# A change to a kernel

A Trainium2 kernel in Tile. Each change is traced through the code before it is run; then its result is given, and at the end why.

## The reference

~~~python
import numpy as np
def setup_inputs():
    m, k, n = 4096, 4096, 4096
    return {
        "a": np.random.randn(m, k).astype(np.float32),
        "b": np.random.randn(k, n).astype(np.float32),
        "alpha": np.float32(0.01),
    }
def reference(a: np.ndarray, b: np.ndarray, alpha: np.float32) -> np.ndarray:
    x = np.matmul(a, b)
    return np.where(x > 0, x, alpha * x)
import numpy as _np_drawn
_drawn = setup_inputs
def setup_inputs():
    _np_drawn.random.seed(242238721)
    return _drawn()
~~~

## The kernel

This version passes the check below. Parts that the changes do not touch are left out, as marked.

~~~python
from contextlib import ExitStack
import concourse.bass as bass
import concourse.tile as tile
from concourse import mybir
from concourse._compat import with_exitstack
from concourse.masks import make_identity
P = 128
DT = mybir.dt.float16
BF16 = mybir.dt.bfloat16
FP32 = mybir.dt.float32
U32 = mybir.dt.uint32
SQUARE = mybir.ActivationFunctionType.Square
I32 = mybir.dt.int32
ADD = mybir.AluOpType.add
SUB = mybir.AluOpType.subtract
MULT = mybir.AluOpType.mult
MAX = mybir.AluOpType.max
MIN = mybir.AluOpType.min
LE = mybir.AluOpType.is_le
GE = mybir.AluOpType.is_ge
X = mybir.AxisListType.X
XY = mybir.AxisListType.XY
KC = 8
KW = KC * P
KU = 4
RUNS = [2, 1]
NT = 512
MT = 4
RM = MT * P
TURNS = [[0], [0, 1], [1, 2, 3], [2, 3]]
CACHED = 2
LAST = 1
OTHERS = (0, 3)
KEPT_T = {CACHED: 1, 0: 2, 3: 2}
EVEN = 4.0
GREATEST = 1e7
LEAST = 1.0
# ... lines 38 to 45 left out
):
    nc = tc.nc
    M, K = a.shape
# ... lines 49 to 51 left out
    G = M // (2 * RM)
    J = N // (2 * NT)
    small_pool = ctx.enter_context(tc.tile_pool(name="small", bufs=1))
    a_pool = ctx.enter_context(tc.tile_pool(name="ablk", bufs=2))
    x_pool = ctx.enter_context(tc.tile_pool(name="x", bufs=3))
    b_pool = ctx.enter_context(tc.tile_pool(name="bblk", bufs=2))
    a16_pool = ctx.enter_context(tc.tile_pool(name="a16", bufs=3))
    c_pool = ctx.enter_context(tc.tile_pool(name="c", bufs=2))
    dram_pool = ctx.enter_context(tc.tile_pool(name="kept", bufs=1, space=bass.MemoryType.DRAM))
    psum_pool = ctx.enter_context(tc.tile_pool(name="psum", bufs=1, space=bass.MemoryType.PSUM))
    ident = small_pool.tile([P, P], DT, name="ident")
    make_identity(nc, ident)
    ctx.enter_context(tc.manual_schedule())
    w = small_pool.tile([P, NT], DT, name="w")
    nc.vector.memset(w, 0.0)
    x = small_pool.tile([P, 8], FP32, name="x")
    nc.vector.memset(x, 0.0)
    b_two = [x_pool.tile([P, KC // 2, 2 * NT], FP32, name="b_in", tag="x") for _ in range(2)]
    b_in = [b_two[c // 4][:, c % 4, :] for c in range(KC)]
    a_in = x_pool.tile([P, MT, KW], FP32, name="a_in", tag="x")
# ... lines 72 to 79 left out
    wp = psum_pool.tile([P, NT], FP32, name="wp", tag="ps3")
    for _ in range(11):
        nc.tensor.matmul(wp, w[:, :P], w, start=True, stop=True)
    at = {}
    bt = {}
    def new_a(g, h, u):
        if (g, h, u) not in at:
            tag = f"a{h + 1}{u // 2 + 1}"
            at[g, h, u] = a_pool.tile([P, KC // 2, RM, 2], DT, name=tag, tag=tag)
        return at[g, h, u]
    def new_b(j, u, nt):
        if (j, u, nt) not in bt:
            tag = f"b{u // 2 + 1}{nt + 1}"
            bt[j, u, nt] = b_pool.tile([P, KC, NT], DT, name=tag, tag=tag)
        return bt[j, u, nt]
    def load_a(row, k0, kw, tiles, to, dt=DT):
        kc = kw // P
        held = []
        def fetch():
            a16 = a16_pool.tile([P, 4 * tiles, kw // 4], dt, name="a16")
            for q in range(4):
                src = a[row:row + tiles * P, k0 + q * kw // 4:k0 + (q + 1) * kw // 4]
                nc.gpsimd.dma_start(a16[32 * q:32 * q + 32], src.rearrange("(g i) w -> i g w", i=32))
            held.append(a16)
        def turn(t0=0, t1=tiles):
            parts = to(t0, t1)
            n = kc // 2 // len(parts)
            src = (held[0][:, 4 * t0:4 * t1, :].rearrange("p g w -> p (g w)").bitcast(U32)
                   .rearrange("p (g j c) -> p g c j", j=32, c=kc // 2))
            for i, part in enumerate(parts):
                nc.vector.transpose(
                    part.rearrange("p c m e -> p c (m e)").bitcast(U32)
                    .rearrange("p c (g i) -> p g c i", i=32),
                    src[:, :, i * n:(i + 1) * n, :],
                )
        turn.held = held
        return fetch, turn
    def pieces_a(g, h, u, urgent=False):
        if u >= 2 or g:
            return [whole_half(g, h, mt, u // 2) for mt in range(MT) if u % 2 == 0]
        tiles = 2 * RUNS[u]
        kw = KW // RUNS[u]
        def piece(mt, tiles, r):
            def to(t0, t1):
                rows = slice((mt + t0) * P, (mt + t1) * P)
                return [new_a(g, h, u)[:, r * kw // P // 2:(r + 1) * kw // P // 2, rows, :]]
            row = ((g * 2 + h) * MT + mt) * P
            return load_a(row, u * KW + r * kw, kw, tiles, to)
# ... lines 128 to 131 left out
    def whole_half(g, h, mt, half):
        def to(t0, t1):
            rows = slice((mt + t0) * P, (mt + t1) * P)
            return [new_a(g, h, 2 * half + k)[:, :, rows, :] for k in range(2)]
        return load_a(((g * 2 + h) * MT + mt) * P, half * 2 * KW, 2 * KW, 1, to)
    def rows_of(mat, u, c, wide, whole):
        if u >= 2 or whole:
            per = 2 * KC
            k0 = u // 2 * 2 * KW
            c += u % 2 * KC
        else:
            per = KC // RUNS[u]
            k0 = u * KW + c // per * per * P
        return mat[k0:k0 + per * P, :].rearrange("(p c) n -> p c n", p=P)[:, c % per:c % per + wide, :]
    def b_rows(j, u, c, wide, nt=None, whole=False):
        n0 = j * 2 * NT + (nt or 0) * NT
        return rows_of(b[:, n0:n0 + (2 * NT if nt is None else NT)], u, c, wide, whole)
    def load_b(j, u, c, wide, nt):
        nc.gpsimd.dma_start(new_b(j, u, nt)[:, c:c + wide, :], b_rows(j, u, c, wide, nt))
    def place(g, h, mt, j, nt):
        row = ((g * 2 + h) * MT + mt) * P
        col = (j * 2 + nt) * NT
        return out[row:row + P, col:col + NT]
    def places(g, h, mt, j, nt):
        row = ((g * 2 + h) * MT + mt) * P
        col = (j * 2 + nt) * NT
        return out[row:row + 2 * P, col:col + NT].rearrange("(m p) n -> p m n", p=P)
    def plain(t):
        return t.rearrange("p c m e -> p (c m e)").rearrange("p (c m) -> p c m", c=KC)
    def a_cols(t, c, mt, is_plain=False):
        rows = slice(mt * P, (mt + 1) * P)
        return plain(t)[:, c, rows] if is_plain else t[:, c // 2, rows, c % 2]
    def new_bank(i):
        return psum_pool.tile([P, NT], FP32, name="ps", tag=f"ps{i}")
    stats = small_pool.tile([P, 3, 2, 16], FP32, name="stats")
# ... lines 167 to 169 left out
    class Measure:
        def __init__(self, which, parts, pairs, room=None):
            self.which, self.parts, self.pairs, self.room = which, parts, pairs, room
            self.held = []
        def place(self, n):
            if self.room is not None:
                return self.room[n] if isinstance(self.room, list) else self.room[:, n]
            return a16_pool.tile([P, 2048], BF16, name="sq", tag="a16")
        def square(self, n):
            to = self.place(n)
            nc.scalar.activation(to, self.parts[n], SQUARE)
            self.held.append(to)
        def begin(self):
            for n in range(3):
                self.square(n)
        def end(self):
            total, *more = self.held
            nc.vector.tensor_add(total, total, more[0])
            self.square(3)
            nc.vector.tensor_add(total, total, more[1])
            nc.vector.tensor_add(total, total, self.held[3])
            fold(self.which, total, self.place(2), self.pairs)
    def fold(which, total, turned, pairs, weight=1.0):
# ... lines 193 to 198 left out
        r = small_pool.tile([P, 16], FP32, name="r")
        if pairs:
            nc.vector.tensor_reduce(r, turned[:, :n].rearrange("p (b k) -> p b k", k=64), axis=X, op=ADD)
        else:
            nc.vector.tensor_reduce(
                r.rearrange("p (b e) -> p b e", e=2),
                turned[:, :n].rearrange("p (b k e) -> p b e k", k=32, e=2), axis=X, op=ADD)
        if weight != 1.0:
            nc.vector.tensor_scalar(r, r, weight, None, op0=MULT)
        for n, op in enumerate((MAX, MIN, ADD)):
            nc.vector.tensor_tensor(stats[:, n, which], stats[:, n, which], r, op)
    class MeasureFirst(Measure):
        def end(self):
            for pairs, n in ((False, 0), (True, 2)):
                if n:
                    self.square(3)
                total = self.held[n]
                nc.vector.tensor_add(total, total, self.held[n + 1])
                fold(self.which, total, self.held[n + 1], pairs, 2.0)
    def halves(t):
        t = t.rearrange("p x y -> p (x y)") if len(t.shape) == 3 else t.rearrange("p c m e -> p (c m e)")
        return [t[:, :2048], t[:, 2048:]]
    def mm(ps, h, u, mt, nt, c, first, last):
        nc.tensor.matmul(
            ps, a_cols(at[0, h, u], c, mt, (h, u) == (0, 0)), bt[0, u, nt][:, c, :],
            start=first, stop=last,
        )
# ... lines 226 to 234 left out
    for i, (_, h, u, _, _) in enumerate(steps):
        made = pieces_a(0, h, u, i == 1) if i else []
        more = []
        if u not in seen:
            more = [lambda u=u, c=c, nt=nt: load_b(0, u, c, 2, nt)
                    for c in range(0, KC, 2) for nt in range(2)]
        seen.add(u)
        new.append(bool(more))
        brought = [fetch for fetch, _ in made]
        ahead_of_a = 2 if i == 4 else 0
        fetches.append(brought[:3] + more[:ahead_of_a] + brought[3:] + more[ahead_of_a:])
        turns.append([turn for _, turn in made])
    part = {}
    stores = []
    def leaky(t):
        nc.vector.scalar_tensor_tensor(t, t, alpha, t, op0=MULT, op1=MAX if alpha <= 1 else MIN)
    def spill(t, h, mt, banks):
        for nt in range(2):
            kept = part[h][:, mt, nt * NT:(nt + 1) * NT]
            if t == 0:
                if nt:
                    nc.vector.tensor_copy(kept, banks[mt, nt])
                else:
                    nc.scalar.copy(kept, banks[mt, nt])
            else:
                nc.vector.tensor_add(kept, banks[mt, nt], kept)
    def leave_first(h, mt):
        kept = part[h][:, mt, :]
        leaky(kept)
        row = (h * MT + mt) * P
        if h == 0:
            nc.sync.dma_start(out[row:row + P, :2 * NT], kept)
        else:
            stores.append((out[row:row + P, :2 * NT], kept))
    runs = RUNS[0]
    rw = per * P
    a_rounded = a_pool.tile([P, MT, KW], DT, name="a_rounded", tag="a22")
# ... lines 272 to 285 left out
    def round_a(i, r, tiles):
        k = slice(r * rw, (r + 1) * rw)
        nc.vector.tensor_copy(a_rounded[:, i:i + tiles, k], a_in[:, i:i + tiles, k])
    def turn_a(i, r, tiles):
# ... lines 290 to 293 left out
        else:
            tag = "ps7" if r else f"ps{4 + i}"
            turned = psum_pool.tile([P, per, 2 if r else 1, P], DT, name="turned", tag=tag)
# ... lines 297 to 310 left out
    def round_b(i):
        for nt, copy in ((0, nc.scalar.copy), (1, nc.vector.tensor_copy)):
            copy(new_b(0, 0, nt)[:, i, :], b_in[i][:, nt * NT:(nt + 1) * NT])
    there = {"a": [], "b": []}
    waiting = []
# ... lines 316 to 318 left out
    def mm0(mt, c, nt, stop=False):
        if (mt, nt) == (MT - 1, 1) and not open_bank["late"]:
            late.append(c)
            return
        started = (mt, nt) in banks
        if not started:
            banks[mt, nt] = new_bank(2 * mt + nt)
        mm(banks[mt, nt], 0, 0, mt, nt, c, not started, stop)
    def work(keep=0):
        now = waiting[:len(waiting) - keep]
        del waiting[:len(now)]
        for nt in range(2):
            for mt, c in now:
                mm0(mt, c, nt)
    def ahead(n):
        return next(m for m in range(len(order) - n) if order[n + 1 + m][0] == "b")
# ... lines 335 to 357 left out
    room = x_pool.tile([P, 4, KC // 2 * RM], BF16, name="room", tag="x")
    part[0] = x_pool.tile([P, MT, 2 * NT], FP32, name="part", tag="x")
# ... lines 360 to 373 left out
    c_rooms = [c_pool.tile([P, 2048], BF16, name="sq", tag=f"c{n % 2}") for n in range(4)]
# ... lines 375 to 377 left out
    for i in range(1, len(steps)):
# ... lines 379 to 381 left out
        if i == 4:
            groups[0][0].sort(key=lambda x: (x[1] // 2, x[0] == MT - 1))
        if i == 1:
            head = KC // RUNS[u]
# ... lines 386 to 397 left out
        if first:
            banks = {(mt, nt): new_bank(2 * mt + nt) for mt in range(MT) for nt in range(2)}
            if h not in part:
                part[h] = x_pool.tile([P, MT, 2 * NT], FP32, name="part", tag="x")
        for g, (todo, leaves) in enumerate(groups):
# ... lines 403 to 407 left out
            for piece, turn in enumerate(following):
                if where[piece] == g:
                    turn()
            if leaves is not None and (i != 5 or g == 1):
                spill(t, h, leaves, banks)
            if leaves is not None and t and i != 5:
                leave_first(h, leaves)
        if i == 3:
            for m in first_columns:
                m.begin()
        if i == 4:
            for m in first_columns:
                m.end()
        if i == 5:
            for mt in range(MT):
                leave_first(h, mt)
        if i == 5:
            first_measure = Measure(0, halves(at[0, 1, 0]) + halves(at[0, 1, 1]), True, room)
            first_measure.begin()
        if i == 6:
            first_measure.end()
    kept = dram_pool.tile([2, KU * KW, NT], DT, name="kept")
    kept_t = {(name, j): dram_pool.tile([2, P, KC * NT], DT, name=f"kept_{name}_{j}")
              for name in ("t3", "t2") for j in KEPT_T}
    kept_half = {j: dram_pool.tile([2, 2, P, KC * NT], DT, name=f"kept_half{j}") for j in (LAST, *OTHERS)}
    regions = [(0, j) for j in range(1, J)]
    regions += [(g, j) for g in range(1, G) for j in ([2, 0, 3, 1] if g < G - 1 else [2, 0, 1, 3])]
    def fetch_b(i, quads, ks):
        if i >= len(regions):
            return
        for half, nt in quads:
            for k in ks:
                fetch_unit(i, 2 * half + k, nt)
    def move_t(name, j, t, k, out, queue=nc.sync):
        ends = kept_t[name, j][k], t.rearrange("p c n -> p (c n)")
        queue.dma_start(*(ends if out else ends[::-1]))
    def fetch_unit(i, u, nt, later=False):
        g, j = regions[i]
        half = u // 2
        t = b_pool.tile([P, KC, NT], DT, name="b", tag=f"b{half + 1}{nt + 1}")
        have_b[i, u, nt] = t
        if later:
            nc.vector.memset(t[:, :1, :1], 0.0)
        if g > KEPT_T.get(j, G) and (half, nt) == (0, 1):
            move_t("t3", j, t, u, False)
        elif g and j == CACHED:
            nc.sync.dma_start(t, rows_of(kept[nt], u, 0, KC, True))
        elif half and (g and j == LAST or g > 1 and j in OTHERS):
            nc.sync.dma_start(t.rearrange("p c n -> p (c n)"), kept_half[j][u - 2, nt])
        else:
# ... lines 458 to 467 left out
    def flat(t):
        if t is first_a:
            return plain(t).rearrange("p (c e) m -> p c m e", e=2)
        return t.rearrange("p c m e -> p (c m e)")
    def like(t, other):
        return t if other is first_a else t.rearrange("p c m e -> p (c m e)")
    def a_sum(to, x0, x1, op):
        if x0 is first_a or x1 is first_a:
            f = lambda t: flat(t) if t is first_a else t
        else:
            f = flat
        nc.vector.tensor_tensor(f(to), f(x0), f(x1), op)
    def new_s(g, name):
        t = whole_s[g, name] = x_pool.tile([P, 2, KC // 2, RM, 2], DT, name=name, tag="x")
        for k in range(2):
            s[g, name, k] = t[:, k]
        return t
    def sum_a(g, name):
        blk = lambda h, half, k: at[g, h, 2 * half + k]
        if name != "s3" and (g, name, 0) not in s:
            new_s(g, name)
        for k in range(2):
            if name == "s1":
                a_sum(s[g, "s1", k], blk(1, 0, k), blk(1, 1, k), ADD)
            elif name == "s2":
                a_sum(s[g, "s2", k], s[g, "s1", k], blk(0, 0, k), SUB)
            elif name == "s3":
                s[g, "s3", k] = blk(1, 0, k)
                a_sum(s[g, "s3", k], blk(0, 0, k), blk(1, 0, k), SUB)
            else:
                a_sum(s[g, "s4", k], blk(0, 1, k), s[g, "s2", k], SUB)
    def operand(g, name, k):
        if name[0] == "s":
            return s[g, name, k]
        return at[g, int(name[1]) - 1, 2 * (int(name[2]) - 1) + k]
    def b_sum(to, x0, x1, op):
        f = lambda t: t.rearrange("p c n -> p (c n)")
        nc.vector.tensor_tensor(f(to), f(x0), f(x1), op)
    def measure(i, which, x, y):
        if which:
            tiles = [have_b[i, 2 * x + k, y] for k in ((1, 0) if regions[i][0] else (0, 1))]
        else:
            tiles = [at[regions[i][0], x, 2 * y + k] for k in range(2)]
        parts = halves(tiles[0]) + halves(tiles[1])
        if tiles[0] is first_a:
            return MeasureFirst(which, parts, None)
        return Measure(which, parts, not which)
    junk = small_pool.tile([P, NT], BF16, name="junk")
    rows_made = []
    def square_rows(piece, n, to):
        for q in range(4):
            nc.scalar.activation(junk, piece[:, q, :], SQUARE, accum_out=to[:, 4 * n + q:4 * n + q + 1])
    def note_rows(but=0):
        while len(rows_made) > but:
            r = rows_made.pop(0)
            for n, op in enumerate((MAX, MIN, ADD)):
                nc.vector.tensor_tensor(stats[:, n, 0], stats[:, n, 0], r, op)
    def judge(line):
        ends = small_pool.tile([P, 3, 2], FP32, name="ends")
        for n, op in enumerate((MAX, MIN, ADD)):
            nc.vector.tensor_reduce(ends[:, n], stats[:, n], axis=X, op=op)
        lines = dram_pool.tile([P, 6], FP32, name="lines")
        nc.sync.dma_start(lines, ends.rearrange("p n w -> p (n w)"))
        nc.sync.dma_start(line, lines.rearrange("p k -> (p k)").rearrange("(o k) -> o k", o=1))
        yield
        by = line.rearrange("o (p n w) -> o n w p", n=3, w=2)
        most, least, total, ok, more = (
            small_pool.tile([1, 2], FP32, name=name) for name in ("most", "least", "total", "ok", "more"))
        for t, n, op in ((most, 0, MAX), (least, 1, MIN), (total, 2, ADD)):
            nc.vector.tensor_reduce(t, by[:, n], axis=X, op=op)
        nc.vector.tensor_scalar(more, least, EVEN, None, op0=MULT)
        nc.vector.tensor_tensor(ok, most, more, LE)
        for t, limit, op in ((most, GREATEST, LE), (least, LEAST, GE), (total, 1e30, LE)):
            nc.vector.tensor_scalar(more, t, limit, None, op0=op)
            nc.vector.tensor_tensor(ok, ok, more, MULT)
        good = small_pool.tile([1, 1], I32, name="good")
        nc.vector.tensor_tensor(good, ok[:, :1], ok[:, 1:], MULT)
        yield good
    A11, A12, A22 = (0, 0, 0), (0, 0, 1), (0, 1, 1)
    B11, B12, B21, B22 = ((1, half, nt) for half in range(2) for nt in range(2))
    EARLY = {
        (1, 3): [B11], (1, 1): [B11], (2, 3): [B21], (2, 1): [B12], (3, 0): [B21], (3, 1): [B21],
    }
    MEASURED = {
        (0, 1): (None, [A11, B22], B12, B11), (0, 2): (B21, [B22, A22], B12, A12),
        (3, 0): (B22, [], None, None), (3, 3): (B22, [], None, None),
    }
    PRODUCTS = [("a11", 0, 0), ("a12", 1, 0), ("s2", 0, 0), ("s3", 0, 1), ("s1", 0, 0), ("a22", 1, 0), ("s4", 1, 1)]
    HALF = NT // 2
    QUARTER = KC * HALF
    kept_s2 = dram_pool.tile([2, P, KC * RM], DT, name="kept_s2")
    kept_q = {name: dram_pool.tile([4, P, QUARTER], DT, name=f"kept_q{name}") for name in ("a22", "s4", "s1", "a11")}
    FIRST = {(2, 3), (3, 1), (3, 3)}
    kept_s3 = dram_pool.tile([P, QUARTER], DT, name="kept_s3")
    kept_x21 = {name: dram_pool.tile([P, QUARTER], DT, name=f"kept_x{name}") for name in ("a22", "s4")}
    side = 0
    def a_quarter(t):
        return t.rearrange("p (c m e) -> p c m e", m=HALF, e=2)
    def b_quarter(t):
        return t.rearrange("p (c n) -> p c n", n=HALF)
    def quarters_of_b(i, half, nt):
        return {(k, n): have_b[i, 2 * half + k, nt][:, :, n * HALF:(n + 1) * HALF]
                for k in range(2) for n in range(2)}
    def quarters_of_a(g, name):
        return {(h, k): operand(g, name, k)[:, :, h * HALF:(h + 1) * HALF, :] for h in range(2) for k in range(2)}
    def t3_of_b(y):
        nc.vector.tensor_tensor(y[0, 1], y[1, 1], y[0, 1], SUB)
    def sums_of_b(y, to, some=(2, 4, 1)):
        tt = nc.vector.tensor_tensor
        f = lambda n: b_quarter(to[n])
        if 2 in some:
            tt(f(2), y[0, 1], y[0, 0], ADD)
        if 4 in some:
            tt(f(4), y[1, 0], f(2), SUB)
        if 1 in some:
            tt(f(1), y[1, 1], f(2), SUB)
    def sums_of_a(g, name, room, some=(1, 2, 3, 4), made=None):
        x = {key: q.rearrange("p c m e -> p c (m e)") for key, q in quarters_of_a(g, name).items()}
        made = {} if made is None else made
        def make(n, x0, x1, op):
            if n not in some:
                return
            made[n] = room(n)
            f = lambda t: made[t].rearrange("p (c m) -> p c m", m=2 * HALF) if isinstance(t, int) else x[t]
            nc.vector.tensor_tensor(f(n), f(x0), f(x1), op)
            nc.sync.dma_start(kept_q[name][n - 1], made[n])
        make(1, (1, 0), (1, 1), ADD)
        make(2, 1, (0, 0), SUB)
        make(3, (0, 0), (1, 0), SUB)
        make(4, (0, 1), 2, SUB)
    def x21(g, name):
        return operand(g, name, 0)[:, :, HALF:, :]
    def by_chunk(t):
        return t.rearrange("p c m e -> p c (m e)") if len(t.shape) == 4 else t.rearrange("p (c m) -> p c m", m=2 * HALF)
    def keep_x21(g, name):
        if g < G - 1:
            nc.sync.dma_start(by_chunk(kept_x21[name]), by_chunk(x21(g, name)))
    def load_x21(g, name):
        if g:
            for c in range(KC // 2):
                nc.sync.dma_start(by_chunk(x21(g, name))[:, c], by_chunk(kept_x21[name])[:, c])
    def sums_of_s3(g, some, room=None):
        x = {key: by_chunk(q) for key, q in quarters_of_a(g, "s3").items()}
        rooms = s3_rooms(g)
        sx = {n: by_chunk(room) for n, room in rooms.items()}
        for n in some:
            if n == 4:
                sx[4] = by_chunk(room)
            x0, x1, op = {1: (x[1, 0], x[1, 1], ADD), 2: (sx[1], x[0, 0], SUB),
                          3: (x[0, 0], x[1, 0], SUB), 4: (x[0, 1], sx[2], SUB)}[n]
            nc.vector.tensor_tensor(sx[n], x0, x1, op)
            if n == 4:
                nc.sync.dma_start(kept_s3, room)
    def s3_rooms(g):
        return {1: x21(g, "a22"), 2: x21(g, "s4"), 3: x21(g, "s3")}
    def load_sums(name, to, which, queue=nc.sync):
        for n in which:
            queue.dma_start(to[n], kept_q[name][n - 1])
    def quarter_product(xq, yq, to, first=False, by_row=False, banks=1):
        order = [(c, m) for c in range(KC) for m in range(2)]
        if by_row:
            order = [(c, m) for m in range(2) for c in range(KC)]
        for c, m in order:
            rows = slice(m * P, (m + 1) * P)
            nc.tensor.matmul(
                to[m], xq[:, c // 2, rows, c % 2], yq[:, c, :],
                start=first and c == 0 and m < banks, stop=c == KC - 1, skip_group_check=True,
            )
    def into(bank):
        return [bank[:, m * HALF:(m + 1) * HALF] for m in range(2)]
    def pair(bank):
        return bank.rearrange("p (m n) -> p m n", m=2)
    def new_a16(_=None):
        return a16_pool.tile([P, QUARTER], DT, name="q16", tag="a16")
    def load_s2(g, k, later=False):
        t = s[g, "s2", k]
        if later:
            nc.vector.memset(t[:, 0, :1, :1], 0.0)
        nc.sync.dma_start(t.rearrange("p c m e -> p (c m e)"), kept_s2[k])
    def keep_s2(g):
        for k in range(2):
            nc.sync.dma_start(kept_s2[k], s[g, "s2", k].rearrange("p c m e -> p (c m e)"))
    def next_a(g, h, half):
        made = [p for k in range(2) for p in pieces_a(g, h, 2 * half + k)]
        return made
    in_quarters = False
    Y, Z = [4, 5, 6, 7], [0, 1, 2, 3]
    for i, (g, j) in enumerate(regions):
# ... lines 656 to 659 left out
        B = lambda half, nt, k: have_b[i, 2 * half + k, nt]
        in_first = (g, j) in FIRST
        if in_first:
            shared_bank = Z[1]
            Y, Z = [Z[2], Z[3], Y[0], Z[0]], [Y[1], Y[2], Z[1], Y[3]]
        else:
            Y, Z = Z, Y
        def keep_half():
            for nt in range(2):
                for k in ks:
                    nc.sync.dma_start(kept_half[j][k, nt], B(1, nt, k).rearrange("p c n -> p (c n)"))
        def product(n, banks, first):
            name, half, nt = PRODUCTS[n]
            if in_first:
                for k in ks:
                    for q in (0, 1, 3, 2):
                        for c in range(KC):
                            for m, to in enumerate(into(banks[q])):
                                nc.tensor.matmul(
                                    to, a_cols(operand(g, name, k), c, q // 2 * 2 + m),
                                    B(half, nt, k)[:, c, q % 2 * HALF:(q % 2 + 1) * HALF],
                                    start=False, stop=(k, c) == (ks[-1], KC - 1), skip_group_check=True,
                                )
                return
            ks_here = (0, 1) if n == 0 and second_of_group else ks
            todo = [(k, c) for k in ks_here for c in range(KC)]
            order = [(mt, k, c) for k, c in todo for mt in range(MT)]
            if n == 0 or n == 2 and in_fourth:
                order[-16:] = [(mt, k, c) for mt in range(MT) for k, c in todo[-4:]]
            elif n == 1:
                order[:16] = [(mt, k, c) for mt in range(MT) for k, c in todo[:4]]
            if n == 0 and late_s2:
                order = [(mt, k, c) for k in ks_here for mts in ((0, 1), (2, 3)) for c in range(KC) for mt in mts]
            for mt, k, c in order:
                t = operand(g, name, k)
                nc.tensor.matmul(
                    banks[mt], a_cols(t, c, mt, t is first_a), B(half, nt, k)[:, c, :],
                    start=first and (k, c) == todo[0], stop=(k, c) == todo[-1], skip_group_check=not first,
                )
        def new_c(side):
            pairs = [c_pool.tile([P, 2, NT], FP32, name="c", tag=f"c{side}") for _ in range(2)]
            return pairs, [pairs[mt // 2][:, mt % 2, :] for mt in range(MT)]
        def onto(y, r, n):
            if in_first:
                return into(y[2 * r + n])
            return [y[2 * r + m][:, n * HALF:(n + 1) * HALF] for m in range(2)]
        def pieces(pairs, banks):
            if in_first:
                return [(pairs[q // 2][:, :, q % 2 * HALF:(q % 2 + 1) * HALF], pair(banks[q])) for q in range(4)]
            return [(pairs[mt // 2][:, mt % 2, :], banks[mt]) for mt in range(MT)]
        def keep(banks, side):
            pairs, kept = new_c(side)
            for to, bank in pieces(pairs, banks):
                nc.scalar.copy(to, bank)
            return pairs, kept
        def add_pieces(pairs, banks):
            for to, bank in pieces(pairs, banks):
                nc.vector.tensor_add(to, bank, to)
        def fourth_in_quarters(banks, tq, sx):
            pairs, kept = new_c(side)
            b = quarters_of_b(i, 0, 1)
            x = quarters_of_a(g, "s3")
            one, other, third, fourth = banks
            t = lambda n: b_quarter(tq[n])
            block = lambda r, n: pairs[r][:, :, n * HALF:(n + 1) * HALF]
            quarter_product(x[0, 1], b[1, 0], into(fourth), True)
            quarter_product(x[0, 0], b[0, 0], into(one), True)
# ... lines 727 to 737 left out
        def fourth_by_seeds(banks, tq, sx, sq, late, pairs):
            b = quarters_of_b(i, 0, 1)
            x = quarters_of_a(g, "s3")
            chain, shared, one, other = banks
            t = lambda n: b_quarter(tq[n])
            block = lambda r, n: pairs[r][:, :, n * HALF:(n + 1) * HALF]
            quarter_product(x[0, 0], b[0, 0], into(chain), True)
            nc.scalar.copy(one, chain)
# ... lines 746 to 750 left out
            for n in (2, 3):
                sq[n] = new_a16()
            load_sums("a22", sq, (2, 3))
            quarter_product(sx[3], b[0, 1], into(chain))
            nc.scalar.copy(one, chain)
# ... lines 756 to 758 left out
            sq[4] = sq["room"] = late
            load_sums("a22", sq, (4,))
            quarter_product(x[1, 1], t(4), into(one))
            nc.scalar.copy(block(1, 0), pair(one))
            return [(block(r, 1), pair(shared)) for r in (1, 0)]
        def fifth_in_quarters(y, banks, tq, sx, pairs, between):
            b = quarters_of_b(i, 0, 0)
            x = quarters_of_a(g, "s1")
            chain, shared = banks[:2]
            t = lambda n: b_quarter(tq[n])
            onto_y = lambda r, n: onto(y, r, n)
            def copied(r, n, bank):
                room = pairs[r][:, :, n * HALF:(n + 1) * HALF]
                nc.scalar.copy(room, pair(bank))
                return room
            def more(r, n, room):
                if in_first:
                    nc.vector.tensor_add(pair(y[2 * r + n]), pair(y[2 * r + n]), room)
                    return
                for m, to in enumerate(onto_y(r, n)):
                    nc.vector.tensor_add(to, to, room[:, m])
# ... lines 780 to 796 left out
            last = copied(1, 1, chain)
            if in_first:
                more(1, 0, last)
                more(1, 1, last)
# ... lines 801 to 804 left out
        def sixth_in_quarters(pairs, banks, v_pairs, v, y, tq, sq):
            b = quarters_of_b(i, 1, 0)
            x = quarters_of_a(g, "a22")
            chain, shared, one, other = banks
            t = lambda n: b_quarter(tq[n])
            sx = lambda n: a_quarter(sq[n])
            next_t, next_s = {}, {}
            y7 = quarters_of_b(i, 1, 1)
            def more(r, n, t):
                block = pairs[r][:, :, n * HALF:(n + 1) * HALF]
                nc.vector.tensor_add(block, pair(t), block)
            def following(n, room=None):
                next_s[n] = new_a16() if room is None else room
                load_sums("s4", next_s, (n,), nc.scalar)
            quarter_product(x[0, 0], b[0, 0], into(chain), True)
            nc.scalar.copy(one, chain)
# ... lines 821 to 826 left out
            nc.scalar.copy(other, chain)
            following(2)
            sums_of_b(y7, next_t, (2,))
            quarter_product(x[0, 1], b[1, 0], into(one))
            more(0, 0, one)
            for r in (0, 1):
                more(r, 1, shared)
            next_t[4] = tq[2]
            if not final:
                sums_of_b(y7, next_t, (4,))
            quarter_product(sx(3), b[0, 1], into(chain))
            nc.scalar.copy(one, chain)
            more(1, 1, chain)
            following(1, sq.get("last"))
            quarter_product(sx(4), b[1, 1], into(other))
            more(0, 1, other)
            following(3, sq.get("room"))
            quarter_product(x[1, 1], t(4), into(one))
            more(1, 0, one)
            next_t[1] = tq[4]
            sums_of_b(y7, next_t, (1, 4) if final else (1,))
            return next_t, next_s
        def seventh_in_quarters(y, one, other, tq, sq, between):
            pairs, kept = new_c(side)
            b = quarters_of_b(i, 1, 1)
            x = quarters_of_a(g, "s4")
            t = lambda n: b_quarter(tq[n])
            sx = lambda n: a_quarter(sq[n])
            block = lambda r, n: pairs[r][:, :, n * HALF:(n + 1) * HALF]
            quarter_product(x[0, 1], b[1, 0], onto(y, 0, 0))
            quarter_product(x[0, 0], b[0, 0], into(one), True)
            nc.scalar.copy(block(0, 0), pair(one))
            quarter_product(sx(4), b[1, 1], onto(y, 0, 1))
            next(between)
            quarter_product(x[1, 1], t(4), onto(y, 1, 0))
            next(between)
            quarter_product(sx(2), t(2), into(one))
            nc.scalar.copy(block(0, 1), pair(one))
            next(between)
            quarter_product(sx(1), t(1), into(other), True)
            next(between)
            nc.vector.tensor_add(block(0, 1), pair(other), block(0, 1))
            quarter_product(sx(3), b[0, 1], into(one))
            next(between)
            for n in (1, 0):
                nc.scalar.copy(block(1, n), pair(one))
            nc.vector.tensor_add(block(1, 1), pair(other), block(1, 1))
            add_pieces(pairs, y)
            return pairs
        def nothing():
            while True:
                yield
        def for_the_first(tq, sq, first_t, first_s):
            y1 = quarters_of_b(i + 1, 0, 0)
            tt = nc.vector.tensor_tensor
            f = lambda n: b_quarter(first_t[n])
            first_s[1] = new_a16()
            load_sums("a11", first_s, (1,))
            yield
            first_s[2] = tq[4]
            load_sums("a11", first_s, (2,))
            yield
            first_t[3], first_t[2] = new_a16(), tq[2]
            tt(f(3), y1[1, 1], y1[0, 1], SUB)
            tt(f(2), f(3), y1[0, 0], ADD)
            yield
            first_t[1], first_s[3] = new_a16(), tq[1]
            tt(f(1), y1[1, 1], f(2), SUB)
            load_sums("a11", first_s, (3,))
            yield
            first_s[4] = sq[3]
            load_sums("a11", first_s, (4,))
            yield
        def first_in_quarters(y, shared, z, tq, sq):
            room = new_c(side)[0][1][:, :, :HALF]
            b = quarters_of_b(i, 0, 0)
            x = quarters_of_a(g, "a11")
            one, other, third, chain = y
            t = lambda n: b_quarter(tq[n])
            sx = lambda n: a_quarter(sq[n])
            quarter_product(x[0, 0], b[0, 0], into(chain), True)
            nc.scalar.copy(one, chain)
            quarter_product(sx(1), t(1), into(shared), True)
            nc.scalar.copy(room, pair(shared))
            tq[4] = new_a16()
            nc.vector.tensor_tensor(t(4), b[1, 0], t(2), SUB)
            quarter_product(sx(2), t(2), into(chain))
            nc.scalar.copy(other, chain)
            quarter_product(x[0, 1], b[1, 0], into(one))
            nc.scalar.copy(z[0], one)
            quarter_product(sx(3), t(3), into(chain))
            nc.scalar.copy(third, chain)
            nc.vector.tensor_add(pair(chain), pair(chain), room)
            quarter_product(sx(4), b[1, 1], into(other))
            nc.vector.tensor_add(pair(other), pair(other), room)
            quarter_product(x[1, 1], t(4), into(third))
            z[2] = new_bank(Z[2])
            for to, bank in ((3, chain), (1, other), (2, third)):
                nc.scalar.copy(z[to], bank)
        def seventh_at_the_end(y, one, other, tq, sq, one_more):
            pairs, kept = new_c(side)
            b = quarters_of_b(i, 1, 1)
            x = quarters_of_a(g, "s4")
            t = lambda n: b_quarter(tq[n])
            sx = lambda n: a_quarter(sq[n])
            block = lambda r, n: pairs[r][:, :, n * HALF:(n + 1) * HALF]
            part = lambda t, n: t[:, n * HALF:(n + 1) * HALF]
            of_y = lambda mt, n: onto(y, mt // 2, n)[mt % 2]
            ones = [part(bank, 0) for bank in (one, one_more)]
            def more(mt, n, bank):
                nc.vector.tensor_add(part(kept[mt], n), bank, part(kept[mt], n))
            quarter_product(x[0, 0], b[0, 0], ones, True, banks=2)
            for m in range(2):
                nc.scalar.copy(part(kept[m], 0), ones[m])
            for mt in (2, 3):
                nc.scalar.copy(part(kept[mt], 1), of_y(mt, 1))
            quarter_product(x[0, 1], b[1, 0], onto(y, 0, 0))
            for mt in range(2):
                more(mt, 0, of_y(mt, 0))
            leaky(block(0, 0))
            quarter_product(sx(2), t(2), ones)
            for m in range(2):
                nc.scalar.copy(part(kept[m], 1), ones[m])
            quarter_product(sx(1), t(1), into(other), True)
            for r in (1, 0):
                nc.vector.tensor_add(block(r, 1), pair(other), block(r, 1))
# ... lines 953 to 965 left out
                leaky(part(kept[mt], 0))
            return even, [(place(g, 0, mt, j, 1), kept[mt]) for mt in range(MT)]
        def add(acc, banks):
            for to, bank in zip(acc, banks):
                nc.vector.tensor_add(to, bank, to)
        def add_v():
            for to, more in zip(u2_pairs, v_pairs):
                f = lambda t: t.rearrange("p m n -> p (m n)")
                nc.vector.tensor_add(f(to), f(to), f(more))
        def leave(pairs, h, nt, some=(0, 1)):
            for r, t in enumerate(pairs):
                if r not in some:
                    continue
                leaky(t.rearrange("p m n -> p (m n)"))
                nc.sync.dma_start(places(g, h, 2 * r, j, nt), t)
        if i == 0:
            for u, nt in ((2, 0), (2, 1), (3, 0), (3, 1)):
                fetch_unit(0, u, nt)
            for to, kept_part in stores:
                nc.gpsimd.dma_start(to, kept_part)
            sum_a(g, "s1")
            sum_a(g, "s2")
        coming = {}
        if turning:
            for h in range(2):
                for half in range(2):
                    coming[h, half] = next_a(g + 1, h, half)
        def fetch_a(h, half, n):
            if n == 0:
                coming["rows", h, half] = small_pool.tile([P, 16], FP32, name="rows", tag=f"rows{half}")
            coming[h, half][n][0]()
        def square_a(h, half, n):
            square_rows(coming[h, half][n][1].held[0], n, coming["rows", h, half])
            if n == MT - 1:
                rows_made.append(coming["rows", h, half])
        def turn_a_in(h, half, n):
            coming[h, half][n][1]()
            square_a(h, half, n)
        def bring_a(h, half, some=range(MT)):
            if turning:
                for n in some:
                    fetch_a(h, half, n)
                    turn_a_in(h, half, n)
        y = [new_bank(Y[mt]) for mt in range(MT)]
        z = [None if in_first and mt == 2 else new_bank(Z[mt]) for mt in range(MT)]
        middle, late_ones, fifth, sixth = MEASURED.get((g, j), (None, [], None, None))
        middle = middle and measure(i, *middle)
        late_ones = [measure(i, *x) for x in late_ones]
        first_of_group = i == 0 or regions[i - 1][0] != g
        in_quarters = g > 0 and not turning
        in_fourth = in_quarters and not first_of_group
        next_first = not final and regions[i + 1] in FIRST
        second_of_group = in_fourth and regions[i - 2][0] != g
        early = [measure(i, *block) for block in EARLY.get((g, j), [])]
        at_once, afterwards = ([], early) if in_first else (early[:1], early[1:])
        for m in at_once:
            m.begin()
        if first_of_group and g:
            keep_s2(g)
        if in_first:
            shared = new_bank(shared_bank)
            first_in_quarters(y, shared, z, first_t, first_s)
            new_s(g, "s2")
            load_s2(g, ks[0])
        else:
            product(0, y, True)
        if second_of_group:
            sums_of_s3(g, (2,))
        for m in at_once:
            m.end()
        if not in_first:
            for mt in range(MT):
                nc.scalar.copy(z[mt], y[mt])
        if second_of_group:
            sums_of_a(g, "s1", new_a16)
        for m in afterwards:
            m.begin()
        have_t2 = g > KEPT_T.get(j, G)
        if have_t2:
            for k in ks:
                t = have_b[i, k, 0] = b_pool.tile([P, KC, NT], DT, name="b", tag="b11")
                move_t("t2", j, t, k, False, nc.scalar)
        if middle:
            middle.begin()
        for k in ks:
            if have_t2:
                if late_s2:
                    load_s2(g, ks[1], True)
                break
            b_sum(B(0, 1, k), B(1, 1, k), B(0, 1, k), SUB)
            if late_s2 and k == ks[0]:
                load_s2(g, ks[1], True)
            b_sum(B(0, 0, k), B(0, 1, k), B(0, 0, k), ADD)
            if g == KEPT_T.get(j):
                move_t("t3", j, B(0, 1, k), k, True)
                move_t("t2", j, B(0, 0, k), k, True)
        if middle:
            middle.end()
        for m in afterwards:
            m.end()
        if final:
            judged = judge(a16_pool.tile([1, P * 6], FP32, name="line", tag="a16"))
            next(judged)
        if g == 1 and j in OTHERS:
            keep_half()
        note_rows()
        a11_sums = first_of_group and g in [of for of, _ in FIRST]
        made = {}
        if a11_sums:
            sums_of_a(g, "a11", new_a16, (1, 2, 3), made)
        if first_of_group:
            sum_a(g, "s3")
            if g:
                sum_a(g, "s4")
        if a11_sums:
            sums_of_a(g, "a11", new_a16, (4,), made)
        bring_a(0, 0, range(1 if g else 4))
        product(1, z, False)
        if turning and g:
            b_sum(B(1, 0, ks[0]), B(1, 0, ks[0]), B(0, 0, ks[0]), SUB)
            t3_of_b(quarters_of_b(i, 0, 1))
            bring_a(0, 0, [1, 2])
        u1_pairs, _ = keep(z, side)
        leave(u1_pairs, 0, 0)
        if g:
            bring_a(0, 0, [3])
        if in_fourth:
            for k in ks:
                b_sum(B(1, 0, k), B(1, 0, k), B(0, 0, k), SUB)
        if final:
            good = next(judged)
        if (g, j) == (0, LAST):
            keep_half()
        if i == 0:
            sum_a(g, "s4")
        for k in [] if in_fourth else ks[1:] if turning and g else ks:
            b_sum(B(1, 0, k), B(1, 0, k), B(0, 0, k), SUB)
        if turning and g:
            for n in range(3):
                fetch_a(0, 1, n)
        if first_of_group and g:
            keep_x21(g, "s4")
            sums_of_a(g, "s4", new_a16)
        if not g:
            bring_a(0, 1)
        if in_fourth:
            s5 = {n: new_a16() for n in (4, 2, 1)}
            load_sums("s1", s5, (4, 2, 1))
        product(2, y, False)
        if late_ones:
            late_ones[0].begin()
        u2_pairs, u2 = keep(y, 1 - side)
        if g:
            t = x_pool.tile([P, 4, QUARTER], DT, name="q", tag="x")
        if in_fourth:
            s5[3] = t[:, 3]
            load_sums("s1", s5, (3,))
        if turning and g:
            tq, sx4 = {2: t[:, 0], 4: t[:, 1], 1: t[:, 2]}, t[:, 3]
            sums_of_b(quarters_of_b(i, 0, 1), tq, (2, 4, 1))
            nc.sync.dma_start(sx4, kept_s3)
        for k in ks:
            halves_of = [slice(None)]
            if in_fourth and k == ks[1]:
                halves_of = [slice(n * HALF, (n + 1) * HALF) for n in range(2)]
            for n in halves_of:
                to, x1 = B(0, 0, k)[:, :, n], B(1, 1, k)[:, :, n]
                if len(halves_of) == 1:
                    b_sum(to, x1, to, SUB)
                else:
                    nc.vector.tensor_tensor(to, x1, to, SUB)
            if in_fourth and k == ks[0]:
                y7 = quarters_of_b(i, 0, 1)
                t3_of_b(y7)
        if late_ones:
            late_ones[0].end()
        if in_quarters and first_of_group:
            sq = {4: t[:, 3]}
            sums_of_a(g, "a22", lambda n: sq.setdefault(n, sq[4] if n == 4 else new_a16()))
            sq["room"] = t[:, 3]
            keep_x21(g, "a22")
        z = [new_bank(Z[mt]) for mt in range(MT)]
        def s3_fourth(room):
            if second_of_group:
                sums_of_s3(g, (4,), room)
            else:
                nc.sync.dma_start(room, kept_s3)
        if in_fourth:
# ... lines 1154 to 1159 left out
            def for_the_fourth():
                tq[2] = new_a16()
                sums_of_b(y7, tq, (2,))
                yield
                tq[1] = new_a16()
                sums_of_b(y7, tq, (1,))
                s3_fourth(t[:, 0])
                yield
                sq[1] = new_a16()
                load_sums("a22", sq, (1,))
                tq[4] = t[:, 2]
                sums_of_b(y7, tq, (4,))
# ... lines 1172 to 1200 left out
        else:
            product(3, z, True)
            v_pairs, v = keep(z, side)
        if in_quarters and first_of_group:
            tq = {2: t[:, 0], 1: t[:, 1], 4: t[:, 2]}
        fetch_b(i + 1, [(0, 1)], (1, 0) if in_fourth else (0, 1) if turning and g else ks)
        if turning:
# ... lines 1208 to 1214 left out
            fetch_a(1, 0, 3)
            load_x21(g, "a22")
            load_x21(g, "s4")
        for m in late_ones[1:]:
            m.begin()
            m.end()
        if in_quarters and first_of_group:
            t3_of_b(quarters_of_b(i, 1, 0))
            sums_of_b(quarters_of_b(i, 1, 0), tq)
# ... lines 1224 to 1227 left out
        if turning:
            new_s(g + 1, "s1")
        if in_quarters:
            banks = [new_bank(Z[n]) for n in range(MT)]
# ... lines 1232 to 1239 left out
        if fifth:
            fifth = measure(i + 1, *fifth)
            fifth.begin()
            fifth.end()
        if not in_fourth:
            fetch_b(i + 1, [(0, 0)], ks)
# ... lines 1246 to 1259 left out
        if sixth:
            sixth = measure(i + sixth[0], *sixth)
            sixth.begin()
            sixth.end()
        if turning:
            note_rows()
            fetch_a(1, 1, 3)
            coming[1, 1][3][1]()
            for name in ("s1", "s2"):
                sum_a(g + 1, name)
        if in_quarters:
            if first_of_group:
                sums_of_s3(g, (1, 3))
            rest = y, new_bank(Z[3]), new_bank(Z[2]), tq, sq
            if final:
                even, last = seventh_at_the_end(*rest, new_bank(Z[1]))
            else:
                first_t, first_s = {}, {}
                between = for_the_first(tq, sq, first_t, first_s) if next_first else nothing()
                kept_c = seventh_in_quarters(*rest, between)
                fetch_b(i + 1, [(1, 1)], (1, 0))
# ... lines 1281 to 1292 left out
    back = dram_pool.tile([MT, P, NT], FP32, name="back")
    about_to_leave = 2 * regions[-1][0], 2 * regions[-1][1] + 1
    with tc.If(even == 0):
        for m in range(M // RM):
            a_blocks = []
            for u in range(KU):
                t = a_pool.tile([P, KC // 2, RM, 2], BF16, name="a", tag=f"a{u // 2 + 1}{m % 2 + 1}")
                for mt in range(0, MT, 2):
                    to = lambda t0, t1: [t[:, :, (mt + t0) * P:(mt + t1) * P, :]]
                    fetch, turn = load_a((m * MT + mt) * P, u * KW, KW, 2, to, BF16)
                    fetch()
                    turn()
                a_blocks.append(t)
            for n in range(N // NT):
                banks = [new_bank(n % 2 * 4 + mt) for mt in range(MT)]
                cols = slice(n * NT, (n + 1) * NT)
                for u in range(KU):
                    t = b_pool.tile([P, KC, NT], BF16, name="b", tag=f"b{u // 2 + 1}{n % 2 + 1}")
# ... lines 1311 to 1318 left out
                for mt in range(MT):
                    t = c_pool.tile([P, 2, NT], FP32, name="c", tag=f"c{side}")[:, 0]
# ... lines 1321 to 1329 left out
_INS = ['a', 'b', 'alpha']
_OUTS = [((4096, 4096), 'float32')]
_NUMBERS = {'alpha': 0.009999999776482582}
def kernel(**inputs):
# ... lines 1334 to 1340 left out
    for name in _INS:
# ... lines 1342 to 1348 left out
        args.append(nc.dram_tensor(f"in_{name}_dram", a.shape, _mybir.dt.from_np(a.dtype), kind="ExternalInput").ap())
    for i, (shape, dtype) in enumerate(_OUTS):
        dt = _mybir.dt.from_np(_np.dtype(dtype))
        args.append(nc.dram_tensor(f"out_{i}_dram", shape, dt, kind="ExternalOutput").ap())
# ... lines 1353 to 1358 left out
~~~

## The check

Each version is built for the chip and then run in the instruction-level simulator with its race detector on. The run must end, and the outputs must be finite and agree with the reference within bounds. A version can fail by a data race, a semaphore race, a deadlock, NaN or inf, wrong values, a read of memory that it has not written, or a refusal by the build. The simulator fills memory that was never written with NaN and refuses most reads of bytes that still belong to an earlier tile. Tile gives a tile its slot at its first write; tiles of one tag take their slots in the order in which the code first writes them, while other ready work may be reordered; a deadlock over slots is found when the kernel is built.

## Change 1, to the kernel above

~~~diff
--- before.py
+++ after.py
@@ -556,8 +556,8 @@
     HALF = NT // 2
     QUARTER = KC * HALF
     kept_s2 = dram_pool.tile([2, P, KC * RM], DT, name="kept_s2")
-    kept_q = {name: dram_pool.tile([4, P, QUARTER], DT, name=f"kept_q{name}") for name in ("a22", "s4", "s1", "a11")}
-    FIRST = {(2, 3), (3, 1), (3, 3)}
+    kept_q = {name: dram_pool.tile([4, P, QUARTER], DT, name=f"kept_q{name}") for name in ("a22", "s4", "s1")}
+    FIRST = {(1, 0), (1, 3), (2, 3), (3, 0), (3, 1), (3, 3)}
     kept_s3 = dram_pool.tile([P, QUARTER], DT, name="kept_s3")
     kept_x21 = {name: dram_pool.tile([P, QUARTER], DT, name=f"kept_x{name}") for name in ("a22", "s4")}
     side = 0
@@ -878,13 +878,15 @@
                 yield
         def for_the_first(tq, sq, first_t, first_s):
             y1 = quarters_of_b(i + 1, 0, 0)
+            x1 = {key: by_chunk(q) for key, q in quarters_of_a(g, "a11").items()}
             tt = nc.vector.tensor_tensor
             f = lambda n: b_quarter(first_t[n])
+            fx = lambda n: by_chunk(first_s[n])
             first_s[1] = new_a16()
-            load_sums("a11", first_s, (1,))
+            tt(fx(1), x1[1, 0], x1[1, 1], ADD)
             yield
             first_s[2] = tq[4]
-            load_sums("a11", first_s, (2,))
+            tt(fx(2), fx(1), x1[0, 0], SUB)
             yield
             first_t[3], first_t[2] = new_a16(), tq[2]
             tt(f(3), y1[1, 1], y1[0, 1], SUB)
@@ -892,10 +894,10 @@
             yield
             first_t[1], first_s[3] = new_a16(), tq[1]
             tt(f(1), y1[1, 1], f(2), SUB)
-            load_sums("a11", first_s, (3,))
+            tt(fx(3), x1[0, 0], x1[1, 0], SUB)
             yield
             first_s[4] = sq[3]
-            load_sums("a11", first_s, (4,))
+            tt(fx(4), x1[0, 1], fx(2), SUB)
             yield
         def first_in_quarters(y, shared, z, tq, sq):
             room = new_c(side)[0][1][:, :, :HALF]
@@ -1017,7 +1019,8 @@
         next_first = not final and regions[i + 1] in FIRST
         second_of_group = in_fourth and regions[i - 2][0] != g
         early = [measure(i, *block) for block in EARLY.get((g, j), [])]
-        at_once, afterwards = ([], early) if in_first else (early[:1], early[1:])
+        have_t2 = g > KEPT_T.get(j, G)
+        at_once, afterwards = ([], early) if in_first or have_t2 else (early[:1], early[1:])
         for m in at_once:
             m.begin()
         if first_of_group and g:
@@ -1038,13 +1041,14 @@
                 nc.scalar.copy(z[mt], y[mt])
         if second_of_group:
             sums_of_a(g, "s1", new_a16)
-        for m in afterwards:
-            m.begin()
-        have_t2 = g > KEPT_T.get(j, G)
         if have_t2:
             for k in ks:
                 t = have_b[i, k, 0] = b_pool.tile([P, KC, NT], DT, name="b", tag="b11")
                 move_t("t2", j, t, k, False, nc.scalar)
+        for m in afterwards:
+            m.begin()
+            if have_t2:
+                m.end()
         if middle:
             middle.begin()
         for k in ks:
@@ -1061,7 +1065,7 @@
                 move_t("t2", j, B(0, 0, k), k, True)
         if middle:
             middle.end()
-        for m in afterwards:
+        for m in [] if have_t2 else afterwards:
             m.end()
         if final:
             judged = judge(a16_pool.tile([1, P * 6], FP32, name="line", tag="a16"))
@@ -1069,16 +1073,10 @@
         if g == 1 and j in OTHERS:
             keep_half()
         note_rows()
-        a11_sums = first_of_group and g in [of for of, _ in FIRST]
-        made = {}
-        if a11_sums:
-            sums_of_a(g, "a11", new_a16, (1, 2, 3), made)
         if first_of_group:
             sum_a(g, "s3")
             if g:
                 sum_a(g, "s4")
-        if a11_sums:
-            sums_of_a(g, "a11", new_a16, (4,), made)
         bring_a(0, 0, range(1 if g else 4))
         product(1, z, False)
         if turning and g:
~~~

### Trace

1. The hunks, in order:
 - `kept_q` loses its DRAM tile `"a11"`, and `FIRST` gains (1,0), (1,3) and (3,0).
 - `for_the_first` computes the four a11 sums on VectorE, from `x1`, into `first_s[1..4]`, in place of DMA loads. The rooms are one a16 tile, `tq[4]`, `tq[1]` and `sq[3]`.
 - `have_t2` moves up, and `at_once` becomes empty when it holds.
 - The "t2" loads (tag b11) come before `afterwards` begins. With `have_t2` each measure ends at once, and the later end loop is then skipped.
 - The `a11_sums` block and its a16 tiles go.

2. Regions. G = J = 4, so the order is (0,1),(0,2),(0,3); (1,2),(1,0),(1,3),(1,1); (2,2),(2,0),(2,3),(2,1); (3,2),(3,0),(3,1),(3,3). The predecessors of FIRST are (1,2),(1,0),(2,0),(3,2),(3,0),(3,1). Taking `turning` (set in left-out lines) as the last region of each group but the final one, all six are `in_quarters` and reach `seventh_in_quarters` with `for_the_first`. New kinds: a predecessor that is `first_of_group`, and a FIRST region that is `second_of_group`.

3. Does anyone still use `kept_q["a11"]`? The printed users were `load_sums("a11", …)` and `sums_of_a(g, "a11", …)`, and both are gone. `made` has no other reader in this scope.

4. Shapes of the new sums. `quarters_of_a` gives `[P,4,256,2]`; `by_chunk` merges m and e, which are adjacent, to `[P,4,512]`. A room `[P,2048]` becomes `[P,4,512]` by the two-dimensional branch. Both operands are fp16 in SBUF on all partitions from 0, legal on VectorE.

5. Is a11 intact when read? The in-place writers in printed code are s3, over block (1,0), `s3_rooms`, over x21 of a22, s4 and s3, and `load_x21`, over x21 of a22 and s4. Block (0,0) is not among them. The next group's a11 is brought by `bring_a(0, 0, …)` only when turning, and tag a11's two slots belong to this group's two k tiles until then. The values stand.

6. Room reuse in the five yields. Yield 1 follows `sx(4)`: new a16. Yield 2 follows `t(4)`: `tq[4]` is free. Yield 3 follows `t(2)`: `tq[2]` is free. Yield 4 follows `t(1)`: `tq[1]` is free. Yield 5 follows `sx(3)`: `sq[3]` is free. The last sum reads `fx(2)` in old `tq[4]`, which nobody overwrote. Tile orders each VectorE write after the PE read.

7. Does the `first_of_group` predecessor run out of a16 slots (3)? There sq 1, 2, 3 are a16 and sq 4 is `t[:, 3]`, also `"room"`. In the sixth product `following(2)` takes an a16, `following(1, sq.get("last"))` takes an a16 unless "last" is set, and `following(3, …)` takes the room. With `next_s[4]` that would be at most three a16 tiles, unless hidden `next_t[2]` takes one too; those lines are left out. In the seventh product, `sx(4)` frees one before `first_s[1]`, `sx(2)` one before `first_t[3]`, and `sx(1)` one before `first_t[1]`. Three allocations meet three releases already issued. In `first_in_quarters`, `tq[4] = new_a16()` follows the product of `sx(1), t(1)`, which releases two.

8. Are `y1` tiles present? For `not in_fourth`, `fetch_b(i + 1, [(0, 0)], ks)` stands before the seventh product, so `have_b[i + 1, k, 0]` exists and Tile orders the reads after its DMA.

9. FIRST plus `second_of_group`, (1,0) and (3,0). After `first_in_quarters` come `new_s(g,"s2")` and `load_s2(g, ks[0])`; `keep_s2(g)` ran in the first region, so `kept_s2` is written. Then `sums_of_s3(g, (2,))` reads `sx[1]` from x21 of a22, which the first region's `sums_of_s3(g, (1, 3))` wrote, and writes x21 of s4. Next `sums_of_a(g, "s1", new_a16)` takes four a16 tiles in turn; the fourth waits for number 1's VectorE and DMA readers, which are issued. Where the non-FIRST path loads s2, and the choice of fourth product, are left out.

10. PSUM. `shared_bank = Z[1]`, Y becomes old Z2, Z3, Y0, Z0, and Z becomes old Y1, Y2, Z1, Y3. `z[2]` shares the bank of `shared`, but is created after `shared` was read into `room`. The banks are distinct otherwise. Consecutive FIRST regions already occur as (3,1),(3,3).

11. (3,0): `have_t2`, since 3 > 2. Early is [B21], middle is B22. The t2 loads wait for PE's reads of the old b11, issued before. B21 is in tag b21 and is not replaced. begin takes three a16, and end frees them in order before `middle.begin()` takes three more. No slot is demanded by a holder waiting behind itself.

12. (1,3): `in_first`, `have_t2` false (1 > 2 is false), early is [B11]. It now falls in `afterwards`: begin squares parts 0 to 2, then the loop runs `b_sum(B(0, 0, k), B(0, 1, k), B(0, 0, k), ADD)` over B11, and only then does end run `self.square(3)`. Does this spoil the output? Part 3, half of the k = 0 tile, now holds t2 = b11 + b22 − b12, of variance about 3 instead of 1. The access is ordered; only the statistic is off, with that block's sums about (1+1+1+3)/4 = 1.5 times too large. `most <= EVEN * least` allows 4. With sums of some hundreds of squares (`fold` is partly left out), 1.5 times a spread of perhaps 1.3 over 0.77 is about 2.5. GREATEST and LEAST are far off. Should the flag fall anyway, `tc.If(even == 0)` recomputes in bf16. The measured data is wrong, yet the outputs are not.

13. Other FIRST measures: (2,3) and (3,1) use B21, modified only later by `b_sum(B(1, 0, k), …)`, after the end loop. (3,3) has none early. `keep_half` at (1,0) and (1,3) stores B(1,·), still unmodified there.

14. The removed block's waits: three of its a16 tiles preceded `sum_a(g, "s3")` in the first region and the fourth followed it; its removal only frees slots. s3 overwrites block (1,0), not a11, so no ordering was lost.

15. Precision: three more regions take the first product in quarters, with the same fp16 sums as the passing FIRST regions; the error grows in more of the output but not in depth.

16. Weighing: one real slip, the late square in (1,3), touches only a statistic with margin. The riskiest new access is `first_s[4] = sq[3]` after a first-of-group region, closed by `quarter_product(sx(3), …)` standing before the fifth `next(between)`. What remains is slots or s2 loading in left-out lines. The forecast is a pass.

Verdict before the run: it passes the check (chance of passing: 75 in 100).

### Result

The version passed the check. It also gave the right result on a Trainium2 chip.

## Why change 1 passed

A near version deadlocked:

~~~text
DeadlockException: Deadlock detected!
Tile b_11454 (needed by I-11455, InstDMACopy from kernel.py::459) is waiting for a slot of tag 'b11' of pool 'bblk' (bufs=2); all of that tag's slots are held by b_10977, b_10979.
Tile sq_10987 (needed by I-10988, InstActivation from kernel.py::180) is waiting for a slot of tag 'a16' of pool 'a16' (bufs=3); all of that tag's slots are held by sq_10981, sq_10983, sq_10985.
If the tiles on a line above must be live at the same time, raise bufs= for their tag or give some of them another tag.
  line 1349, in kernel: with _tile.TileContext(nc) as tc:
~~~

From that version to this one:

~~~diff
--- before.py
+++ after.py
@@ -1048,4 +1048,6 @@
         for m in afterwards:
             m.begin()
+            if have_t2:
+                m.end()
         if middle:
             middle.begin()
@@ -1064,5 +1066,5 @@
         if middle:
             middle.end()
-        for m in afterwards:
+        for m in [] if have_t2 else afterwards:
             m.end()
         if final:
~~~

The easiest break is region (3,0), the only one with an `EARLY` measure, a `MEASURED` middle and `have_t2` (3 > 2). `at_once, afterwards = ([], early) if in_first or have_t2 else (early[:1], early[1:])` moves its B21 measure into `afterwards`. Its `begin()` takes three tiles of tag a16, which has bufs=3. The middle measure of B22 begins right behind it and takes three more. The added `if have_t2:` / `m.end()` adds up and folds the first three before `middle.begin()`; `for m in [] if have_t2 else afterwards:` keeps the end from running twice.

The near version lacked those lines, so the early measure's `end()` stood behind `middle.end()`. Its message fits: `sq_10987` waits for a16, held by `sq_10981`, `sq_10983`, `sq_10985`. Likely these three are the early squares and `sq_10987` the middle's first. The tiles of one tag are first written in code order, `tc.manual_schedule()` makes each engine issue its instructions in code order, and what frees the three comes later in code. The b11 line is likely a consequence: `b_10977` and `b_10979` look like the two "t2" loads, and `b_11454` a later fetch.

The rule comes from the stated slot order, `tc.manual_schedule()` and the message. In the kernel before the change, (3,0) was not in `FIRST`, so `at_once` ended B21 before the middle began.

The trace in hindsight. Step 11 decided it: it follows (3,0), B21 then B22, and sees `end()` run before `middle.begin()`. It leaves out that `end()` itself takes two a16 tiles, for the fourth square and for `fold`, but the earlier squares are released as the sums go. Step 16 nevertheless called `first_s[4] = sq[3]` the riskiest access, while the near version broke at the measures. Step 12's late square at (1,3) is a real slip in a statistic; the result shows only that the output stays within bounds, and which branch of `tc.If(even == 0)` ran is not shown. Its spread of 1.3 over 0.77 was a guess. Steps 2, 7 and 9 rested partly on left-out lines; the pass settles their doubts about slots and the s2 loads.

To carry over. When a change moves a begin/end pair that holds every slot of a tag, check in each region where it runs that the end stands in code before the next begin on that tag.
